# A change to a kernel

A Trainium2 kernel in Tile for eight cores. Each change is traced through the code before it is run; then its result is given, and at the end why.

## The inputs

From the reference program:

~~~python
D_MODEL = 1024
BATCH = 1
SEQ = 512
DEPTH = 1
GDN_H = 4
GDN_DK = 128
GDN_DV = 128
GDN_W = GDN_H * GDN_DV
CONV_W = 4
CHUNK = 64
SB_H = 4
SB_D = 128
SB_W = SB_H * SB_D
Q_BLOCK = 128
MEM_H = 4
MEM_D = 128
MEM_W = MEM_H * MEM_D
N_MEM = 256
N_BRANCH = 3
D_FF = 4 * D_MODEL
EPS = 1e-6
IN_SIZES = (3 * GDN_W, GDN_W, GDN_H, GDN_H, 3 * SB_W, MEM_W, N_BRANCH * D_MODEL)
D_IN = sum(IN_SIZES)
kernel_name = "hybrid_gdn_stickbreak_memxattn_gated_merge"
_drawn_inputs = setup_float32
def setup_float32(seed: int = 0) -> dict:
    key = jax.random.key(0)
    ks = jax.random.split(key, 24)
    f32 = jnp.float32
    nrm = lambda k, shape, scale: jax.random.normal(k, shape, f32) * scale
    gain = lambda k, n: 1.0 + 0.02 * jax.random.normal(k, (DEPTH, n), f32)
    dt = jnp.exp(jax.random.uniform(ks[5], (DEPTH, GDN_H), f32, np.log(1e-3), np.log(1e-1)))
    return {
        "x": nrm(ks[0], (BATCH, SEQ, D_MODEL), 1.0),
        "mem": nrm(ks[1], (BATCH, N_MEM, D_MODEL), 1.0),
        "norm1_g": gain(ks[2], D_MODEL),
        "w_in": nrm(ks[3], (DEPTH, D_MODEL, D_IN), D_MODEL ** -0.5),
        "conv_w": nrm(ks[4], (DEPTH, CONV_W, 3 * GDN_W), CONV_W ** -0.5),
        "a_log": jnp.log(jax.random.uniform(ks[6], (DEPTH, GDN_H), f32, 1.0, 16.0)),
        "dt_bias": jnp.log(jnp.expm1(dt)),
        "gdn_norm_g": gain(ks[7], GDN_DV),
        "sb_q_norm_g": gain(ks[8], SB_D),
        "sb_k_norm_g": gain(ks[9], SB_D),
        "mem_norm_g": gain(ks[10], D_MODEL),
        "w_mem_kv": nrm(ks[11], (DEPTH, D_MODEL, 2 * MEM_W), D_MODEL ** -0.5),
        "mem_q_norm_g": gain(ks[12], MEM_D),
        "mem_k_norm_g": gain(ks[13], MEM_D),
        "w_br_gdn": nrm(ks[14], (DEPTH, GDN_W, D_MODEL), GDN_W ** -0.5),
        "w_br_sb": nrm(ks[15], (DEPTH, SB_W, D_MODEL), SB_W ** -0.5),
        "w_br_mem": nrm(ks[16], (DEPTH, MEM_W, D_MODEL), MEM_W ** -0.5),
        "w_o": nrm(ks[17], (DEPTH, D_MODEL, D_MODEL), D_MODEL ** -0.5),
        "norm2_g": gain(ks[18], D_MODEL),
        "w_up": nrm(ks[19], (DEPTH, D_MODEL, D_FF), D_MODEL ** -0.5),
        "w_down": nrm(ks[20], (DEPTH, D_FF, D_MODEL), D_FF ** -0.5),
    }
def setup_float32(seed=0):
    import zlib
    import numpy as np
    out = dict(_drawn_inputs(seed))
    spreads = {}
    factors = {'norm1_g': 4.036,
     'gdn_norm_g': 21.83,
     'sb_q_norm_g': 32.046,
     'sb_k_norm_g': 27.096,
     'mem_norm_g': 8.0,
     'mem_q_norm_g': 8.0,
     'mem_k_norm_g': 8.0,
     'norm2_g': 12.304}
    for name, (base, spread) in spreads.items():
        noise = np.random.default_rng([zlib.crc32(name.encode()), seed]).standard_normal(out[name].shape)
        drawn = base * np.exp(spread * noise) if base else spread * noise
        out[name] = __import__('jax').numpy.asarray(drawn.astype(out[name].dtype))
    for name, factor in factors.items():
        out[name] = (out[name] * factor).astype(out[name].dtype)
    return out
def setup_inputs():
    return {k: jnp.asarray(v).astype(jnp.bfloat16) for k, v in setup_float32(0).items()}
~~~

## The kernel

This version passes the check below. Parts that the changes do not touch are left out, as marked.

~~~python
from contextlib import ExitStack
from concourse import mybir
import concourse.bass as bass
BF = mybir.dt.bfloat16
F32 = mybir.dt.float32
A = mybir.ActivationFunctionType
ALU = mybir.AluOpType
EPS = 1e-6
CORES = ("core_a", "core_b", "hbm")
GROUPS = [list(range(8))]
def input_shard_spec():
    col = (None, None, CORES)
    return {
        "w_br_gdn": col,
        "w_br_sb": col,
        "w_br_mem": col,
        "w_o": col,
        "w_up": col,
        "w_down": (None, CORES, None),
    }
def kernel(tc, ins, outs):
    nc = tc.nc
    V, S, G, T = nc.vector, nc.scalar, nc.gpsimd, nc.tensor
# ... lines 24 to 28 left out
    ds = bass.ds
    I = lambda r: getattr(r, "ins", r)
# ... lines 31 to 46 left out
    ):
        def sb(shape, dt, name, tag=None):
            return P.tile(shape, dt, name=name, tag=tag or name)
        def tmp(n, dt, name):
            kind = "b" if dt == BF else "f"
            size = 512 if n > 256 else 256
            t_ = W.tile([128, size], dt, name=name, tag=f"{kind}{size}")
            return t_[:, 0:n]
        def tmp4(dt, name):
            return tmp(512, dt, name).rearrange("p (c s) -> p c s", c=4)
        def acc():
            return PA.tile([128, 512], F32, name="acc", tag="acc")
        def aux():
            return PA.tile([128, 512], F32, name="aux", tag="aux")
        def auxb():
            return PA.tile([128, 512], BF, name="auxb", tag="aux")
        def gdn(i):
            return PB.tile([128, 512], F32, name=f"gdn{i}", tag=f"gdn{i}")
# ... lines 65 to 80 left out
        def wcol(base, name):
            t_ = sb([128, 8, 128], BF, name, tag={"wk": "t2c", "wv": "t2d", "wq": "t2e"}.get(name, name))
            nc.sync.dma_start(out=t_[:], in_=w_in[:, ds(base + h * 128, 128)].rearrange("(k p) c -> p k c", p=128))
            return t_
        onesf = sb([128, 128], F32, "onesf")
        V.memset(onesf[:], 1.0)
        warm = W.tile([128, 512], BF, name="warm", tag="b512")
# ... lines 88 to 98 left out
        def sel(out_, in_, pattern, op, base, cm):
            G.affine_select(out=out_, in_=in_, pattern=pattern, compare_op=op, fill=0.0, base=base, channel_multiplier=cm)
        ident = sb([128, 128], BF, "ident")
# ... lines 102 to 104 left out
        triub = sb([128, 128], BF, "triub")
# ... lines 106 to 111 left out
        for n, m in enumerate((1, 2, 4, 8, 16, 32, 64)):
# ... lines 113 to 118 left out
            else:
                t_ = W.tile([128, 64], BF, name=f"bdt{m}", tag="bdt", bufs=2)
# ... lines 121 to 125 left out
        def colvec(src, n, name):
            t_ = sb([128, n], BF, name)
            nc.sync.dma_start(out=t_[:], in_=src.rearrange("(k p) -> p k", p=128))
            return t_
        wskv = sb([128, 8, 2, 128], BF, "wskv")
        wqq = sb([128, 8, 2, 128], BF, "wqq")
        wmkv = sb([128, 8, 2, 128], BF, "wmkv")
        wg = sb([128, 8, 3, 128], BF, "wg")
        def wpart(dst, src, off):
            nc.sync.dma_start(out=dst, in_=src[:, ds(off, 128)].rearrange("(k p) c -> p k c", p=128))
# ... lines 136 to 145 left out
        wq = wcol(0, "wq")
        skg = colvec(ins["sb_k_norm_g"][0], 1, "skg")
        sqg = colvec(ins["sb_q_norm_g"][0], 1, "sqg")
        mqg = colvec(ins["mem_q_norm_g"][0], 1, "mqg")
        gng = colvec(ins["gdn_norm_g"][0], 1, "gng")
        n2g = sb([128, 1], BF, "n2g")
        nc.sync.dma_start(out=n2g[:], in_=ins["norm2_g"][0, ds(pid * 128, 128)].unsqueeze(1))
        mkg = colvec(ins["mem_k_norm_g"][0], 1, "mkg")
        wpart(wg[:, :, 2, :], w_in, 4104 + 2 * 1024 + pid * 128)
        wz = wcol(1536, "wz")
# ... lines 156 to 160 left out
        held = sb([1, 2], BF, "held")
        def hold_loads(i, t_, fn):
            gate_ = nc.sync.dma_start(out=held[:, i:i + 1], in_=t_[0:1, 0:1])
            with tc.issue_after(I(gate_)):
                fn()
        def mid_loads():
            for i in (1, 0):
                wpart(wg[:, :, i, :], w_in, 4104 + i * 1024 + pid * 128)
            nc.sync.dma_start(out=xo[:], in_=x[:, ds(pid * 128, 128)].rearrange("(t p) c -> p t c", p=128))
            for t_, nm in zip(wbr, ("w_br_gdn", "w_br_sb", "w_br_mem")):
                nc.sync.dma_start(out=t_[:], in_=ins[nm][0].rearrange("(k p) c -> p k c", p=128))
            nc.sync.dma_start(out=wo[:], in_=ins["w_o"][0].rearrange("(k p) c -> p k c", p=128))
        def end_loads():
            for i in range(4):
                nc.sync.dma_start(out=wup[:, 2 * i:2 * i + 2, :], in_=ins["w_up"][0][i * 256:(i + 1) * 256, :].rearrange("(k p) c -> p k c", p=128))
            for i in range(4):
                nc.sync.dma_start(out=wdn[:, i, :], in_=ins["w_down"][0][i * 128:(i + 1) * 128, :])
        sh = {n: sb(v_[0], v_[1], n) for n, v_ in shared_shapes.items() if v_}
        cc = ctx.enter_context(tc.collective(replica_groups=GROUPS, shared_outs=[t_[:] for t_ in sh.values()], sems=len(shared_shapes)))
        sh.update(skn=sh["x1a0"], svn=sh["x1a1"], mkvn=sh["mixa0"])
        AG = "R p f -> S p R f"
        def bcast(name, src, pat=AG, kind="repeat"):
            s_ = cc.sems[sid[name]]
            inc = cc.remote_dma_broadcast_einops(sh[name][:], src, remote_sem=s_, **{kind: pat})
            cc.wait_inc(s_, inc, acquire=[sh[name][:]])
        def rstd(dst, src, eps=None):
            S.activation(dst, src, A.Ln, bias=epst[:, 0:1])
            return S.activation(dst, dst, A.Exp, scale=-0.5)
        class Norm:
            def __init__(self, src, t, gb, dT, nm, both_v=False):
                self.src, self.t, self.gb, self.dT, self.nm, self.both_v = src, t, gb, dT, nm, both_v
            def load(self):
                t = self.t
                self.ssq = sb([128, 1], F32, f"{self.nm}ssq{t}")
                junk = W.tile([128, 1024], BF, name="junk", tag="junk", bufs=1)
                self.xg = W.tile([128, 1024], BF, name="xg", tag="xg", bufs=2)
                S.activation(junk[:], self.src[:, t, :], A.Square, scale=1.0 / 32, accum_out=self.ssq[:])
                V.tensor_mul(self.xg[:], self.src[:, t, :], self.gb[:])
                rstd(self.ssq[:], self.ssq[:])
                self.dg = sb([128, 128], BF, f"{self.nm}dg{t}")
                V.tensor_scalar(self.dg[:], ident[:], self.ssq[:], None, op0=ALU.mult)
            def trans(self, banks):
                self.ps = banks
                for hf in range(2):
                    for k in range(4):
                        kk_ = hf * 4 + k
                        T.matmul(self.ps[hf][:, k * 128:(k + 1) * 128], lhsT=self.xg[:, kk_ * 128:(kk_ + 1) * 128], rhs=self.dg[:], start=True, stop=True)
            def evac(self):
                t = self.t
                for hf in range(2):
                    o_ = self.dT[:, hf * 4:hf * 4 + 4, t * 128:(t + 1) * 128]
                    i_ = self.ps[hf][:].rearrange("p (k s) -> p k s", k=4)
                    if hf or self.both_v:
                        self.last_v = V.tensor_copy(o_, i_)
                    else:
                        self.last_s = S.copy(o_, i_)
        def proj(ps, w, rhs, n):
            for k in range(8):
                mm = T.matmul(ps, lhsT=w[:, k, :], rhs=rhs[:, k, :], start=(k == 0), stop=(k == 7))
            return mm
        hT = sb([128, 8, 512], BF, "hT")
# ... lines 222 to 225 left out
        def tile_proj(t):
            ts = slice(t * 128, (t + 1) * 128)
            for k in range(8):
                T.matmul(abv[:, t, :], lhsT=hT[:, k, ts], rhs=wab[:, k, :], start=(t == 0 and k == 0), stop=(t == 3 and k == 7), skip_group_check=True)
            for k in range(8):
                T.matmul(kps[:, ts], lhsT=wk[:, k, :], rhs=hT[:, k, ts], start=(t == 0 and k == 0), stop=(t == 3 and k == 7), skip_group_check=True)
        ET = mybir.EngineType
        with tc.manual_schedule(engines={ET.PE, ET.Activation, ET.DVE}):
# ... lines 234 to 248 left out
            tile_proj(3)
        def ownv(a):
            return a.rearrange("p (i two) -> p i two", two=2)[:, :, ds(par, 1)].squeeze(2)
        after_start = ExitStack()
        after_start.enter_context(tc.issue_after(I(xn[3].last_s)))
        after_start.enter_context(tc.issue_after(I(xn[3].last_v)))
        dw = sb([128, 3, 4, 128], BF, "dw", tag="t3")
        cwf = sb([128, 3, 4], F32, "cwf")
# ... lines 257 to 259 left out
        hTo = sb([128, 8, 256], BF, "hTo")
        G.tensor_copy(hTo[:].unsqueeze(3), hT[:].rearrange("p k (i two) -> p k i two", two=2)[:, :, :, ds(par, 1)])
        mn = Norm(mt, 0, mgb, sb([128, 8, 128], BF, "mT"), "m")
        mn.xg = W.tile([128, 1024], BF, name="xg", tag="xg", bufs=2)
# ... lines 264 to 271 left out
        hp = tc.high_priority
        last_tanh = []
        tbl = []
        def after_tanh(fn):
            if not tbl:
                with ExitStack() as es:
                    for lt in last_tanh:
                        es.enter_context(tc.issue_after(I(lt)))
                    tbl.append(S.preload_act_table_set("natural_log_exp_and_others"))
            with tc.issue_after(I(tbl[0])):
                return fn()
        def flat(a):
            return a[:].rearrange("p c s -> p (c s)")
        def bc(col):
            return col.unsqueeze(2).to_broadcast([128, 4, 128])
        def silu2(ps, n, name):
            th = tmp(n, BF, name + "th")
            with tc.issue_after(I(lnsp)):
                last_tanh.append(S.activation(th, ps, A.Tanh, scale=0.5))
            o = sb([128, n], BF, name + "o")
            V.scalar_tensor_tensor(o[:], th, 1.0, ps, op0=ALU.add, op1=ALU.mult)
            return o
        def silu2e(ps, n, name):
            sg = tmp(n, F32, name + "sg")
            S.activation(sg, ps, A.Exp, scale=-1.0)
            V.tensor_scalar(sg, sg, 1e30, None, op0=ALU.min)
            after_tanh(lambda: S.activation(sg, sg, A.Ln, bias=1.0))
            S.activation(sg, sg, A.Exp, scale=-1.0)
            o = sb([128, n], BF, name + "o")
            V.scalar_tensor_tensor(o[:], sg, 2.0, ps, op0=ALU.mult, op1=ALU.mult)
            return o
        def conv_pre(ps, name, own=False):
            pre = W.tile([128, 520], BF, name=name + "pre", tag="pre", bufs=2)
            V.memset(pre[:, 0:3], 0.0)
            S.copy(pre[:, ds(3 - par, 512)] if own else pre[:, 3:515], ps)
            return pre
        def conv_mm(cp, pre, i, j, own=False):
            if own:
                view = pre[:, 0:516].rearrange("p (i two) -> p i two", two=2)
                T.matmul(cp[:, 0:256], lhsT=dw[:, i, j, :], rhs=view[:, j // 2:j // 2 + 256, j % 2], start=(j == 0), stop=(j == 3))
            else:
                T.matmul(cp[:], lhsT=dw[:, i, j, :], rhs=pre[:, j:j + 512], start=(j == 0), stop=(j == 3))
        def rstd2(ap):
            with hp():
                G.tensor_scalar(ap, ap, EPS, None, op0=ALU.add)
                G.tensor_tensor(ap, ap, mhalf[:, 0:1].to_broadcast(list(ap.shape)), op=ALU.pow)
        def to_T(pt, blks, gain, name):
            n = len(blks)
            for i, b in enumerate(blks):
                T.transpose(pt[:, i * 128:(i + 1) * 128], b, ident[:])
            o = sb([128, n * 128], BF, name)
            S.activation(o[:], pt[:, 0:n * 128], A.Copy, scale=gain)
            return o
        R = {"ln": [], "late": [], "fin": False}
        def accb():
            return PA.tile([128, 512], BF, name="accb", tag="acc")
        def sumsq(blks, name):
            ssq = sb([128, len(blks)], F32, name)
            for n, b in enumerate(blks):
                jk = tmp(128, BF, "jk")
                S.activation(jk, b, A.Square, scale=128 ** -0.5, accum_out=ssq[:, n:n + 1])
            return ssq
        def gate(i, bank=None):
            gp = acc() if bank is None else gdn(bank)
            for k in range(8):
                T.matmul(gp[:], lhsT=wg[:, k, i, :], rhs=hT[:, k, :], start=(k == 0), stop=(k == 7))
                if k < 7:
                    yield
            gt = sb([128, 512], F32, f"gate{i}", tag=("wz", "mt", "wmkv")[i])
            gpv = gp[:].rearrange("p (i two) -> p two i", two=2)
            gtv = gt[:].rearrange("p (two i) -> p two i", two=2)
            def evac():
                with ExitStack() as es:
                    for l_ in R["ln"]:
                        es.enter_context(tc.issue_after(I(l_)))
                    S.activation(gtv, gpv, A.Tanh, scale=0.5)
                R[f"gate{i}"] = gt
            if R["fin"]:
                evac()
            else:
                R["late"].append(evac)
            yield
        pend = []
        def later(n, fn):
            pend.append([n, fn])
        def tick():
            due = [p_ for p_ in pend if p_[0] <= 0]
            pend[:] = [p_ for p_ in pend if p_[0] > 0]
            for p_ in pend:
                p_[0] -= 1
            for _, fn in due:
                fn()
        mixp = [None, None]
        def branch(n, i):
            for p in range(2):
                yp = aux()
                for hh in range(4):
                    R["last_mm"] = T.matmul(yp[:, 0:256], lhsT=wbr[i][:, hh, :], rhs=sh[f"rcv{i}"][:, 2 * hh + p, :], start=(hh == 0), stop=(hh == 3))
                    if hh == 1:
                        yield
                gy = sb([128, 256], F32, f"gy{i}{p}", tag="BM%d" % (1 << (2 * i + p)))
                gt = R[f"gate{i}"][:, p * 256:(p + 1) * 256]
                V.scalar_tensor_tensor(gy[:], gt, 1.0, yp[:, 0:256], op0=ALU.add, op1=ALU.mult)
                if n:
                    dst = sb([128, 256], F32, f"mx{i}{p}", tag=("BM64", "LW")[p]) if n == 1 else sb([128, 256], BF, f"mx{i}{p}")
                    V.tensor_add(dst[:], gy[:], mixp[p][:])
                    mixp[p] = dst
                else:
                    mixp[p] = gy
                if n == 2:
                    bcast(f"mixa{p}", mixp[p][:])
                yield
        def fillers():
            def silu_chain(ps, n, name, done, o4=4, o5=5, eng=V):
                sg = tmp(n, F32, name + "sg")
                o = sb([128, n], BF, name + "o")
                later(0, lambda: S.activation(sg, ps, A.Exp, scale=-1.0))
                later(1, lambda: eng.tensor_scalar(sg, sg, 1e30, None, op0=ALU.min))
                later(2, lambda: R["ln"].append(S.activation(sg, sg, A.Ln, bias=1.0)))
                later(3, lambda: S.activation(sg, sg, A.Exp, scale=-1.0))
                later(o4, lambda: V.scalar_tensor_tensor(o[:], sg, 2.0, ps, op0=ALU.mult, op1=ALU.mult))
                later(o5, lambda: done(o))
# ... lines 394 to 399 left out
            def m_sq():
                junk = W.tile([128, 1024], BF, name="junk", tag="junk", bufs=1)
                S.activation(junk[:], mt[:, 0, :], A.Square, scale=1.0 / 32, accum_out=mn.ssq[:])
# ... lines 403 to 415 left out
            sko = sb([128, 256], BF, "sko")
            mask_p(8)
            def send_k():
                V.tensor_mul(sko[:].rearrange("p (t c) -> p t c", t=2), kvv[:, :, 0, :], kss[:].unsqueeze(2).to_broadcast([128, 2, 128]))
                bcast("skn", sko[:])
                rstd2(mn.ssq[:])
                mn.dg = sb([128, 128], BF, "mdg")
                G.tensor_scalar(mn.dg[:], ident[:], mn.ssq[:], None, op0=ALU.mult)
                G.tensor_tensor(rb[:], sse[:], mhalf[:, 0:1].to_broadcast([128, 4]), op=ALU.pow)
                mask_p(16)
                bcast("svn", svo[:])
                hold_loads(0, sko, mid_loads)
            later(5, send_k)
            yield
            cp = acc()
            for j in range(4):
                conv_mm(cp, vpre, 2, j)
                if j < 3:
                    yield
            silu_chain(cp[:], 512, "v", lambda o: R.__setitem__("vs", o), 6, 6)
            later(4, lambda: (V.tensor_mul(beg[:], pcol[:], egc), V.tensor_mul(kv_[:, :, 0, :], kp, bc(beg[:]))))
            later(8, lambda: V.tensor_mul(kde[:], kp, bc(eg2)))
            yield
            qqp = aux()
            for t in range(2):
                for k in range(8):
                    T.matmul(qqp[:, t * 256:(t + 1) * 256], lhsT=hTo[:, k, t * 128:(t + 1) * 128], rhs=wqq[:, k].rearrange("p i c -> p (i c)"), start=(k == 0), stop=(k == 7))
                    if k % 2 and not (t and k == 7):
                        yield
            qqv = qqp[:].rearrange("p (b c) -> p b c", c=128)
            qq = sb([128, 4, 128], BF, "qq")
            qss_ = sb([128, 4], F32, "qqss")
            def qq_sq(bs):
                for b in bs:
                    jk = tmp(128, BF, "jk")
                    S.activation(jk, qqv[:, b, :], A.Square, scale=128 ** -0.5, accum_out=qss_[:, b:b + 1])
            def qq_pow():
                qq_sq(range(4))
                rstd2(qss_[:])
                mask_p(32)
                mask_p(64)
            def qq_mul():
                V.tensor_mul(qq[:], qqv, qss_[:].unsqueeze(2).to_broadcast([128, 4, 128]))
                for j in range(4):
                    G.tensor_scalar(dw[:, 0, j, :], ident[:], cwf[:, 0, j:j + 1], None, op0=ALU.mult)
                R["eA"] = sb([128, 4, 128], BF, "eA")
                G.tensor_mul(R["eA"][:], E[:], triub[:].unsqueeze(1).to_broadcast([128, 4, 128]))
                R["qq"] = qq
            later(0, qq_pow)
            later(4, qq_mul)
            yield
            pt = accb()
            vs = R["vs"]
            for c in range(4):
                T.transpose(pt[:, c * 128:(c + 1) * 128], vs[:, c * 128:(c + 1) * 128], ident[:])
            pv_ = pt[:].rearrange("p (c s) -> p c s", c=4)
            def kv_v():
                V.scalar_tensor_tensor(rb[:], rb[:], 0.5, beta[:], op0=ALU.mult, op1=ALU.mult)
                V.tensor_mul(kv_[:, :, 1, :], pv_, bc(rb[:]))
            later(1, kv_v)
            yield
            mT = mn.dT
            bk = []
            for hf in range(2):
                pt = acc()
                bk.append(pt)
                for k in range(4):
                    kk_ = hf * 4 + k
                    T.matmul(pt[:, k * 128:(k + 1) * 128], lhsT=mn.xg[:, kk_ * 128:(kk_ + 1) * 128], rhs=mn.dg[:], start=True, stop=True)
                if not hf:
                    S.copy(mT[:, 0:4, :], bk[0][:].rearrange("p (k s) -> p k s", k=4))
                yield
            later(1, lambda: V.tensor_copy(mT[:, 4:8, :], bk[1][:].rearrange("p (k s) -> p k s", k=4)))
            gsc = sb([128, 2], F32, "gsc")
            gkf = sb([128, 2], F32, "gkf")
            qps = acc()
            for k in range(4):
                T.matmul(qps[:], lhsT=wq[:, k, :], rhs=hT[:, k, :], start=(k == 0), stop=False)
                if k == 1:
                    V.tensor_scalar(gsc[:, 0:1], sqg[:], 128 ** -0.5, None, op0=ALU.mult)
                    V.tensor_scalar(gsc[:, 1:2], mqg[:], 128 ** -0.5, None, op0=ALU.mult)
                    V.tensor_copy(gkf[:, 0:1], skg[:])
                    V.tensor_copy(gkf[:, 1:2], mkg[:])
                yield
            skr = lambda t: sh["skn"][:, ds(2 * h + t // 2, 1), (t % 2) * 128:(t % 2) * 128 + 128].squeeze(1)
            svr = lambda t: sh["svn"][:, ds(2 * h + t // 2, 1), (t % 2) * 128:(t % 2) * 128 + 128].squeeze(1)
            mkr = lambda t, i: sh["mkvn"][:, ds(2 * h + t, 1), i * 128:(i + 1) * 128].squeeze(1)
            qq = R["qq"]
            sqT = to_T(auxb(), [qq[:, 0, :], qq[:, 2, :]], gsc[:, 0:1], "sqT")
            yield
            skT = to_T(auxb(), [skr(t) for t in range(4)], gkf[:, 0:1], "skT")
            yield
            mkp = acc()
            for k in range(4):
                T.matmul(mkp[:, 0:256], lhsT=mT[:, k, :], rhs=wmkv[:, k].rearrange("p i c -> p (i c)"), start=(k == 0), stop=False)
                if k == 1:
                    yield
# ... lines 513 to 519 left out
            def mk_sq():
                jk = tmp(128, BF, "jk")
                S.activation(jk, mkp[:, 0:128], A.Square, scale=128 ** -0.5, accum_out=mss[:])
                S.copy(mko[:, 128:256], mkp[:, 128:256])
                rstd2(mss[:])
            def mk_send():
                V.tensor_scalar(mko[:, 0:128], mkp[:, 0:128], mss[:], None, op0=ALU.mult)
                bcast("mkvn", mko[:])
                hold_loads(1, mko, end_loads)
            later(0, mk_sq)
            later(2, mk_send)
            yield
            offs = [(0, 0, 256), (0, 256, 192), (1, 0, 128), (1, 128, 64)]
            fo_ = [0, 256, 448, 576]
            aw = sb([128, 640], F32, "aw")
# ... lines 535 to 539 left out
            def sb_step(b, step):
                _, f0, n = halves[b]
                z, fs = zps[b][:, 0:n], slice(f0, f0 + n)
                if step == 0:
                    S.activation(ew[:, fs], z, A.Abs)
                elif step == 1:
                    S.activation(ew[:, fs], ew[:, fs], A.Exp, scale=-1.0)
                elif step == 2:
                    R["ln"].append(S.activation(ew[:, fs], ew[:, fs], A.Ln, bias=1.0))
                elif step == 3:
                    V.scalar_tensor_tensor(aw[:, fs], z, 0.0, ew[:, fs], op0=ALU.min, op1=ALU.subtract)
                elif step == 4:
                    V.tensor_sub(Lw[:, fs], aw[:, fs], z)
                    for t in (0, 1) if b == 0 else (2, 3):
                        G.tensor_mul(Lw[:, fo_[t]:fo_[t] + 64], Lw[:, fo_[t]:fo_[t] + 64], mo[:])
                    R[f"Lw{b}"] = Lw
            for t, (b, o, n) in enumerate(offs):
                T.matmul(zps[b][:, o:o + n], lhsT=skT[:, t * 128:(t + 1) * 128], rhs=sqT[:, 64 * t:256], start=True, stop=True)
                if t == 1:
                    for k in range(5):
                        later(k, lambda k=k: sb_step(0, k))
                    yield
            for k in range(5):
                later(k + 1, lambda k=k: sb_step(1, k))
            yield
            for k in range(4, 8):
                T.matmul(qps[:], lhsT=wq[:, k, :], rhs=hT[:, k, :], start=False, stop=(k == 7))
                if k < 7:
                    yield
            qpre = conv_pre(qps[:], "q", own=True)
            yield
            qmT = to_T(accb(), [qq[:, 1, :], qq[:, 3, :]], gsc[:, 1:2], "qmT")
            yield
            kmT = to_T(accb(), [mkr(t, 0) for t in range(2)], gkf[:, 1:2], "kmT")
            yield
            scp = acc()
            for t in range(2):
                T.matmul(scp[:, t * 256:(t + 1) * 256], lhsT=qmT[:, t * 128:(t + 1) * 128], rhs=kmT[:], start=True, stop=True)
# ... lines 578 to 580 left out
            def sm0():
                V.tensor_reduce(out=nmx[:], in_=scp[:].rearrange("p (t m) -> p t m", t=2), axis=mybir.AxisListType.X, op=ALU.max)
                V.tensor_scalar(nmx[:], nmx[:], -1.0, None, op0=ALU.mult)
            def sm1(t):
                S.activation(pe[:, t, :], scp[:, t * 256:(t + 1) * 256], A.Exp, bias=nmx[:, t:t + 1], accum_out=dn[:, t:t + 1])
            def sm2():
                V.reciprocal(dn[:], dn[:])
                for t in range(2):
                    V.tensor_scalar(pe[:, t, :], pe[:, t, :], dn[:, t:t + 1], None, op0=ALU.mult)
                R["pe"] = pe
            later(0, sm0)
            later(1, lambda: sm1(0))
            later(2, lambda: sm1(1))
            later(3, sm2)
            yield
            cp2 = gdn(0)
            for j in range(4):
                conv_mm(cp2, qpre, 0, j, own=True)
                if j == 1:
                    yield
            def q_done(o):
                R["qs"] = o
                R["qd"] = sb([128, 256], BF, "qd")
                V.tensor_mul(R["qd"][:], o[:], egB[:])
                R["qss"] = sb([128, 256], BF, "qss")
                S.activation(R["qss"][:], o[:], A.Square, scale=(128 * EPS) ** 0.5)
            silu_chain(cp2[:, 0:256], 256, "q", q_done)
            yield
            zp = acc()
            for k in range(8):
                T.matmul(zp[:, 0:256], lhsT=wz[:, k, :], rhs=hTo[:, k, :], start=(k == 0), stop=(k == 7))
                if k % 2 and k < 7:
                    yield
            gnh = sb([128, 1], F32, "gnh")
            G.tensor_scalar(gnh[:], gng[:], 0.5, None, op0=ALU.mult)
            def z_done(o):
                R["zgg"] = sb([128, 256], F32, "zgg")
                G.tensor_scalar(R["zgg"][:], o[:], gnh[:], None, op0=ALU.mult)
            silu_chain(zp[:, 0:256], 256, "z", z_done)
            yield
            bps = [aux(), aux()]
            Lw0, Lw1 = R["Lw0"], R["Lw1"]
            for t, (b, o, n) in enumerate(offs):
                T.matmul(bps[b][:, o:o + n], lhsT=tril[:], rhs=Lw[:, fo_[t]:fo_[t] + n], start=(t in (0, 2)), stop=False, skip_group_check=True)
            yield
            for t, (b, o, n) in enumerate(offs):
# ... lines 627 to 630 left out
            def att_step(b, step):
                _, f0, n = halves[b]
                fs = slice(f0, f0 + n)
                if step == 0:
                    V.tensor_add(aw[:, fs], aw[:, fs], bps[b][:, 0:n])
                else:
                    S.activation(att[:, fs], aw[:, fs], A.Exp)
                    for t in (0, 1) if b == 0 else (2, 3):
                        G.tensor_mul(att[:, fo_[t]:fo_[t] + 64], att[:, fo_[t]:fo_[t] + 64], mo[:])
                    R[f"att{b}"] = att
            later(0, lambda: att_step(0, 0))
            later(1, lambda: (att_step(0, 1), att_step(1, 0)))
            later(2, lambda: att_step(1, 1))
            yield
            g1 = gate(1)
            pp = accb()[:].rearrange("p (m q) -> p m q", m=2)
            pe = R["pe"]
            for t in range(2):
                for m in range(2):
                    T.transpose(pp[:, m, t * 128:(t + 1) * 128], pe[:, t, m * 128:(m + 1) * 128], ident[:])
            peT = sb([128, 2, 256], BF, "peT")
            V.tensor_copy(peT[:], pp)
            yield
            extra(2)
            kq = gdn(1)
            qs = R["qs"]
            for c in range(4):
                T.matmul(kq[:, c * 64:(c + 1) * 64], lhsT=ks[:, c * 128:(c + 1) * 128], rhs=qs[:, c * 64:(c + 1) * 64], start=True, stop=True)
            R["AT"] = sb([128, 256], BF, "AT")
            V.tensor_mul(R["AT"][:], kq[:, 0:256], ownv(flat(R["eA"])))
            yield
            next(g1)
            yield
            mop = aux()
            for m in range(2):
                T.matmul(mop[:, 0:256], lhsT=mkr(m, 1), rhs=peT[:, m, :], start=(m == 0), stop=(m == 1))
            sendm = sb([128, 256], BF, "sendm")
            V.tensor_copy(sendm[:], mop[:, 0:256])
# ... lines 669 to 672 left out
            for t in range(4):
                n = 256 - 64 * t
                T.matmul(sop[:, 64 * t:256], lhsT=svr(t), rhs=att[:, fo_[t]:fo_[t] + n], start=(t == 0), stop=(t == 3), skip_group_check=True)
            sends = sb([128, 256], BF, "sends")
            V.tensor_copy(sends[:], sop[:, 0:256])
            bcast("rcv1", sends[:])
            yield
            for _ in g1:
                yield
            xop = auxb()
            for t in range(4):
                T.transpose(xop[:, t * 128:(t + 1) * 128], xo[:, t, :], ident[:])
            xoT = sb([128, 512], F32, "xoT", tag="t2c")
            V.tensor_copy(xoT[:].rearrange("p (two i) -> p two i", two=2), xop[:].rearrange("p (i two) -> p two i", two=2))
            n2f = sb([128, 1], F32, "n2f")
            V.tensor_copy(n2f[:], n2g[:])
            R["xoT"], R["n2f"] = xoT, n2f
            yield
            for _ in range(2):
                next(spare, None)
                yield
            yield from branch(0, 1)
            for _ in spare:
                yield
            yield from branch(1, 2)
            yield from branch(2, 0)
        stream = fillers()
        def spare_units():
            yield from gate(2, 2)
            yield from gate(0, 0)
        spare = spare_units()
        def extra(n):
            for _ in range(n):
                next(spare, None)
        def fill(n):
            for _ in range(n):
                if next(stream, "end") == "end":
                    while pend:
                        tick()
                    return
                tick()
# ... lines 714 to 733 left out
            beta = sb([128, 4], F32, "beta")
            last_tanh.append(S.activation(beta[:], bcol[:], A.Tanh, scale=0.5))
        fill(5)
        with hp():
# ... lines 738 to 744 left out
            GB = gdn(3)
# ... lines 746 to 755 left out
            E = sb([128, 4, 128], BF, "E")
            R["e"] = S.activation(E[:], dD, A.Exp, scale=-1.0)
            tbl.append(S.preload_act_table_set("natural_log_exp_and_others"))
        kv_ = sb([128, 4, 2, 128], BF, "kv_", tag="t2d")
        rb = sb([128, 4], F32, "rb")
        fill(3)
        with hp():
# ... lines 763 to 774 left out
            LW = sb([128, 4, 128], BF, "LW")
            BM = {m: sb([128, 4, 128], BF, f"BM{m}") for m in (1, 2, 4, 8, 16, 32, 64)}
            def mask(m, s):
                cs = slice(2 * s, 2 * s + 2)
                return V.tensor_mul(BM[m][:, cs, :], LW[:, cs, :], lm[m].unsqueeze(1).to_broadcast([128, 2, 128]))
            for c in range(4):
                V.scalar_tensor_tensor(LW[:, c, :], kk[:, c * 128:(c + 1) * 128], pcol[:, c:c + 1], E[:, c, :], op0=ALU.mult, op1=ALU.mult)
                if c % 2:
                    mask(1, c // 2)
            def mask_p(m):
                return G.tensor_mul(BM[m][:], LW[:], lm[m].unsqueeze(1).to_broadcast([128, 4, 128]))
            mask_p(4)
        egB = sb([128, 256], BF, "egB")
# ... lines 788 to 797 left out
        TT, TM = [None, None], [None, None]
        ib = ident[:].unsqueeze(1).to_broadcast([128, 2, 128])
        Wn = [None, None]
        def inv_y(m, s):
            with hp():
                pY = gdn(2 if m == 1 and s else 0)
                if m == 1:
                    for c in range(2):
                        T.matmul(pY[:, c * 128:(c + 1) * 128], lhsT=BM[1][:, 2 * s + c, :], rhs=ident[:], start=True, stop=True)
                    TT[s] = W.tile([128, 2, 128], BF, name="TT", tag=f"TT{s}", bufs=2)
                    TM[s] = W.tile([128, 2, 128], BF, name="TM", tag=f"TM{s}", bufs=2)
# ... lines 809 to 819 left out
                Wn[s] = W.tile([128, 2, 128], BF, name="Wn", tag=f"Wn{s}", bufs=2)
# ... lines 821 to 824 left out
        def inv_x(m, s):
            with hp():
                nTT = W.tile([128, 2, 128], BF, name="TT", tag=f"TT{s}", bufs=2)
                nTM = W.tile([128, 2, 128], BF, name="TM", tag=f"TM{s}", bufs=2) if m < 64 else None
# ... lines 829 to 839 left out
            def copy_tm():
                if m < 64:
                    S.copy(flat(nTM), pX[:, 256:512])
            return copy_tm
        steps = [(inv_y, 1)] + [(f_, m) for m in (2, 4, 8, 16, 32, 64) for f_ in (inv_y, inv_x)]
        for k in range(len(steps)):
# ... lines 846 to 850 left out
            elif k > 1:
                f_, m = steps[k - 1]
                late_ops.append(f_(m, 1))
            for fn in late_ops:
                if fn:
                    fn()
            extra(2 if k == 5 else 0)
            fill((2, 2, 4, 3, 3)[k] if k < 5 else 2)
            extra(2 if k == 12 else 0)
        def TTc(c):
            return TT[c // 2][:, c % 2, :]
        uw = sb([128, 4, 2, 128], BF, "uw", tag="t2e")
        nw = sb([128, 4, 128], BF, "nw")
        inv_x(64, 1)
        for s in range(2):
            with hp():
                p_ = gdn(1 + 2 * s)
                for c in range(2):
# ... lines 869 to 874 left out
                if s:
                    V.tensor_copy(o_, p_[:])
                    S.mul(on, pn[:, 0:256], -1.0)
                else:
                    S.copy(o_, p_[:])
                    V.tensor_scalar(on, pn[:, 0:256], -1.0, None, op0=ALU.mult)
            if not s:
                extra(1)
                fill(1)
        fill(2)
        nPT = sb([128, 2, 128], BF, "nPT")
        with hp():
            p_ = gdn(1)
            for c in range(2):
                T.matmul(p_[:, c * 128:(c + 1) * 128], lhsT=uw[:, c + 1, 0, :], rhs=kde[:, c + 1, :], start=True, stop=True)
# ... lines 890 to 893 left out
        for c in range(4):
            with hp():
# ... lines 896 to 909 left out
                if c:
                    pv = gdn(1)
                    T.matmul(pv[:, 0:128], lhsT=TTc(c), rhs=kv_[:, c, 1, :], start=True, stop=False)
                    T.matmul(pv[:, 0:128], lhsT=nw[:, c, :], rhs=st_bf[c][:], start=False, stop=True)
                    v_ = sb([128, 128], BF, f"vn{c}")
                    S.copy(v_[:], pv[:, 0:128])
                    vn.append(v_[:])
            fill(3)
            extra((0, 1, 0, 0)[c])
        fill(3)
        sendg = sb([128, 256], BF, "sendg")
        qd, qss, AT, zgg = R["qd"], R["qss"], R["AT"], R["zgg"]
        def fin_gdn(chunks, bank):
            lo, n = chunks[0] * 64, len(chunks) * 64
            with hp():
                oT = gdn(bank)
                for i, c in enumerate(chunks):
                    cs, o_ = slice(c * 64, (c + 1) * 64), oT[:, i * 64:(i + 1) * 64]
# ... lines 928 to 946 left out
                fill(2)
        bcast("rcv0", sendg[:])
        R["fin"] = True
        for fn in reversed(R["late"]):
            fn()
        fill(1000)
        pe_order.__exit__(None, None, None)
# ... lines 954 to 959 left out
        def keep_warm(after, n):
            with tc.issue_after(I(after)):
                wp = aux()
                for _ in range(n):
                    T.matmul(wp[:], lhsT=wo[:, 0, :], rhs=wup[:, 0, :], start=True, stop=True)
# ... lines 965 to 985 left out
        def bank():
            nb[0] += 1
            return banks[nb[0] % 5]()
# ... lines 989 to 1006 left out
        V.tensor_reduce(out=rs2[:], in_=sh["sqa"][:].rearrange("p r t -> p t r"), axis=mybir.AxisListType.X, op=ALU.add)
# ... lines 1008 to 1025 left out
        def reduce(t):
            fp = aux()
            for r in range(8):
                T.matmul(fp[:, 0:128], lhsT=ident[:], rhs=sh[f"prt{t}"][:, r, :], start=(r == 0), stop=(r == 7))
            fo = sb([128, 128], BF, f"fo{t}")
            V.tensor_add(fo[:], fp[:, 0:128], x1t[:, t * 128:(t + 1) * 128])
            bcast(f"fin{t}", fo[:])
            nc.sync.dma_start(out=outv[t // 2, (t % 2) * 128:(t % 2) * 128 + 128, :], in_=sh[f"fin{t}"][:].rearrange("p r f -> p (r f)"))
# ... lines 1034 to 1047 left out
~~~

## The check

Each version is built for the chip and then run in the instruction-level simulator with its race detector on. The run must end, and the outputs must be finite and agree with the reference within bounds. A version can fail by a data race, a semaphore race, a deadlock, NaN or inf, wrong values, a read of memory that it has not written, or a refusal by the build. The simulator fills memory that was never written with NaN and refuses most reads of bytes that still belong to an earlier tile. Tile gives a tile its slot at its first write; tiles of one tag take their slots in the order in which the code first writes them, while other ready work may be reordered; a deadlock over slots is found when the kernel is built.

## Change 1, to the kernel above

~~~diff
--- before.py
+++ after.py
@@ -422,7 +422,8 @@
                 mn.dg = sb([128, 128], BF, "mdg")
                 G.tensor_scalar(mn.dg[:], ident[:], mn.ssq[:], None, op0=ALU.mult)
                 G.tensor_tensor(rb[:], sse[:], mhalf[:, 0:1].to_broadcast([128, 4]), op=ALU.pow)
-                mask_p(16)
+                for m_ in (16, 32, 64):
+                    mask_p(m_)
                 bcast("svn", svo[:])
                 hold_loads(0, sko, mid_loads)
             later(5, send_k)
@@ -436,43 +437,41 @@
             later(4, lambda: (V.tensor_mul(beg[:], pcol[:], egc), V.tensor_mul(kv_[:, :, 0, :], kp, bc(beg[:]))))
             later(8, lambda: V.tensor_mul(kde[:], kp, bc(eg2)))
             yield
-            qqp = aux()
-            for t in range(2):
-                for k in range(8):
-                    T.matmul(qqp[:, t * 256:(t + 1) * 256], lhsT=hTo[:, k, t * 128:(t + 1) * 128], rhs=wqq[:, k].rearrange("p i c -> p (i c)"), start=(k == 0), stop=(k == 7))
-                    if k % 2 and not (t and k == 7):
-                        yield
-            qqv = qqp[:].rearrange("p (b c) -> p b c", c=128)
-            qq = sb([128, 4, 128], BF, "qq")
-            qss_ = sb([128, 4], F32, "qqss")
-            def qq_sq(bs):
-                for b in bs:
-                    jk = tmp(128, BF, "jk")
-                    S.activation(jk, qqv[:, b, :], A.Square, scale=128 ** -0.5, accum_out=qss_[:, b:b + 1])
-            def qq_pow():
-                qq_sq(range(4))
-                rstd2(qss_[:])
-                mask_p(32)
-                mask_p(64)
-            def qq_mul():
-                V.tensor_mul(qq[:], qqv, qss_[:].unsqueeze(2).to_broadcast([128, 4, 128]))
+            def dw_q():
                 for j in range(4):
-                    G.tensor_scalar(dw[:, 0, j, :], ident[:], cwf[:, 0, j:j + 1], None, op0=ALU.mult)
-                R["eA"] = sb([128, 4, 128], BF, "eA")
-                G.tensor_mul(R["eA"][:], E[:], triub[:].unsqueeze(1).to_broadcast([128, 4, 128]))
-                R["qq"] = qq
-            later(0, qq_pow)
-            later(4, qq_mul)
-            yield
-            pt = accb()
-            vs = R["vs"]
-            for c in range(4):
-                T.transpose(pt[:, c * 128:(c + 1) * 128], vs[:, c * 128:(c + 1) * 128], ident[:])
-            pv_ = pt[:].rearrange("p (c s) -> p c s", c=4)
-            def kv_v():
-                V.scalar_tensor_tensor(rb[:], rb[:], 0.5, beta[:], op0=ALU.mult, op1=ALU.mult)
-                V.tensor_mul(kv_[:, :, 1, :], pv_, bc(rb[:]))
-            later(1, kv_v)
+                    S.activation(dw[:, 0, j, :], ident[:], A.Copy, scale=cwf[:, 0, j:j + 1])
+            later(3, dw_q)
+            gsc = sb([128, 2], F32, "gsc")
+            gkf = sb([128, 2], F32, "gkf")
+            qps = acc()
+            for k in range(8):
+                T.matmul(qps[:], lhsT=wq[:, k, :], rhs=hT[:, k, :], start=(k == 0), stop=(k == 7))
+                if k == 1:
+                    V.tensor_scalar(gsc[:, 0:1], sqg[:], 128 ** -0.5, None, op0=ALU.mult)
+                    V.tensor_scalar(gsc[:, 1:2], mqg[:], 128 ** -0.5, None, op0=ALU.mult)
+                    V.tensor_copy(gkf[:, 0:1], skg[:])
+                    V.tensor_copy(gkf[:, 1:2], mkg[:])
+                if k < 7:
+                    yield
+            qpre = conv_pre(qps[:], "q", own=True)
+            yield
+            cp2 = gdn(2)
+            for j in range(4):
+                conv_mm(cp2, qpre, 0, j, own=True)
+                if j == 1:
+                    yield
+            def q_done(o):
+                R["qs"] = o
+            def q_more():
+                o = R["qs"]
+                R["qd"] = sb([128, 256], BF, "qd")
+                G.tensor_mul(R["qd"][:], o[:], egB[:])
+                R["qss"] = sb([128, 256], BF, "qss")
+                with hp():
+                    G.tensor_scalar(R["qss"][:], o[:], 128 * EPS, None, op0=ALU.mult)
+                    G.tensor_mul(R["qss"][:], R["qss"][:], o[:])
+            R["q_more"] = q_more
+            silu_chain(cp2[:, 0:256], 256, "q", q_done)
             yield
             mT = mn.dT
             bk = []
@@ -486,25 +485,13 @@
                     S.copy(mT[:, 0:4, :], bk[0][:].rearrange("p (k s) -> p k s", k=4))
                 yield
             later(1, lambda: V.tensor_copy(mT[:, 4:8, :], bk[1][:].rearrange("p (k s) -> p k s", k=4)))
-            gsc = sb([128, 2], F32, "gsc")
-            gkf = sb([128, 2], F32, "gkf")
-            qps = acc()
-            for k in range(4):
-                T.matmul(qps[:], lhsT=wq[:, k, :], rhs=hT[:, k, :], start=(k == 0), stop=False)
-                if k == 1:
-                    V.tensor_scalar(gsc[:, 0:1], sqg[:], 128 ** -0.5, None, op0=ALU.mult)
-                    V.tensor_scalar(gsc[:, 1:2], mqg[:], 128 ** -0.5, None, op0=ALU.mult)
-                    V.tensor_copy(gkf[:, 0:1], skg[:])
-                    V.tensor_copy(gkf[:, 1:2], mkg[:])
-                yield
-            skr = lambda t: sh["skn"][:, ds(2 * h + t // 2, 1), (t % 2) * 128:(t % 2) * 128 + 128].squeeze(1)
-            svr = lambda t: sh["svn"][:, ds(2 * h + t // 2, 1), (t % 2) * 128:(t % 2) * 128 + 128].squeeze(1)
-            mkr = lambda t, i: sh["mkvn"][:, ds(2 * h + t, 1), i * 128:(i + 1) * 128].squeeze(1)
-            qq = R["qq"]
-            sqT = to_T(auxb(), [qq[:, 0, :], qq[:, 2, :]], gsc[:, 0:1], "sqT")
-            yield
-            skT = to_T(auxb(), [skr(t) for t in range(4)], gkf[:, 0:1], "skT")
-            yield
+            qqp = aux()
+            def qq_half(t):
+                for k in range(8):
+                    T.matmul(qqp[:, t * 256:(t + 1) * 256], lhsT=hTo[:, k, t * 128:(t + 1) * 128], rhs=wqq[:, k].rearrange("p i c -> p (i c)"), start=(k == 0), stop=(k == 7))
+                    if k % 2 and not (t and k == 7):
+                        yield
+            yield from qq_half(0)
             mkp = acc()
             for k in range(4):
                 T.matmul(mkp[:, 0:256], lhsT=mT[:, k, :], rhs=wmkv[:, k].rearrange("p i c -> p (i c)"), start=(k == 0), stop=False)
@@ -528,6 +515,63 @@
                 hold_loads(1, mko, end_loads)
             later(0, mk_sq)
             later(2, mk_send)
+            yield
+            yield from qq_half(1)
+            qqv = qqp[:].rearrange("p (b c) -> p b c", c=128)
+            qq = sb([128, 4, 128], BF, "qq")
+            qss_ = sb([128, 4], F32, "qqss")
+            def qq_sq(bs):
+                for b in bs:
+                    jk = tmp(128, BF, "jk")
+                    S.activation(jk, qqv[:, b, :], A.Square, scale=128 ** -0.5, accum_out=qss_[:, b:b + 1])
+            def qq_pow():
+                qq_sq(range(4))
+                rstd2(qss_[:])
+                R["eA"] = sb([128, 4, 128], BF, "eA")
+                G.tensor_mul(R["eA"][:], E[:], triub[:].unsqueeze(1).to_broadcast([128, 4, 128]))
+                R["q_more"]()
+            def qq_mul():
+                V.tensor_mul(qq[:], qqv, qss_[:].unsqueeze(2).to_broadcast([128, 4, 128]))
+                R["qq"] = qq
+            later(0, qq_pow)
+            later(4, qq_mul)
+            yield
+            pt = accb()
+            vs = R["vs"]
+            for c in range(4):
+                T.transpose(pt[:, c * 128:(c + 1) * 128], vs[:, c * 128:(c + 1) * 128], ident[:])
+            pv_ = pt[:].rearrange("p (c s) -> p c s", c=4)
+            def kv_v():
+                V.scalar_tensor_tensor(rb[:], rb[:], 0.5, beta[:], op0=ALU.mult, op1=ALU.mult)
+                V.tensor_mul(kv_[:, :, 1, :], pv_, bc(rb[:]))
+            later(1, kv_v)
+            yield
+            zp = acc()
+            for k in range(8):
+                T.matmul(zp[:, 0:256], lhsT=wz[:, k, :], rhs=hTo[:, k, :], start=(k == 0), stop=(k == 7))
+                if k % 2 and k < 7:
+                    yield
+            gnh = sb([128, 1], F32, "gnh")
+            G.tensor_scalar(gnh[:], gng[:], 0.5, None, op0=ALU.mult)
+            def z_done(o):
+                R["zgg"] = sb([128, 256], F32, "zgg")
+                V.tensor_scalar(R["zgg"][:], o[:], gnh[:], None, op0=ALU.mult)
+            silu_chain(zp[:, 0:256], 256, "z", z_done)
+            yield
+            qq = R["qq"]
+            skr = lambda t: sh["skn"][:, ds(2 * h + t // 2, 1), (t % 2) * 128:(t % 2) * 128 + 128].squeeze(1)
+            svr = lambda t: sh["svn"][:, ds(2 * h + t // 2, 1), (t % 2) * 128:(t % 2) * 128 + 128].squeeze(1)
+            mkr = lambda t, i: sh["mkvn"][:, ds(2 * h + t, 1), i * 128:(i + 1) * 128].squeeze(1)
+            sqT = to_T(auxb(), [qq[:, 0, :], qq[:, 2, :]], gsc[:, 0:1], "sqT")
+            yield
+            skT = to_T(auxb(), [skr(t) for t in range(4)], gkf[:, 0:1], "skT")
+            yield
+            kq = gdn(2)
+            qs = R["qs"]
+            for c in range(4):
+                T.matmul(kq[:, c * 64:(c + 1) * 64], lhsT=ks[:, c * 128:(c + 1) * 128], rhs=qs[:, c * 64:(c + 1) * 64], start=True, stop=True)
+            R["AT"] = sb([128, 256], BF, "AT")
+            V.tensor_mul(R["AT"][:], kq[:, 0:256], ownv(flat(R["eA"])))
             yield
             offs = [(0, 0, 256), (0, 256, 192), (1, 0, 128), (1, 128, 64)]
             fo_ = [0, 256, 448, 576]
@@ -562,12 +606,6 @@
             for k in range(5):
                 later(k + 1, lambda k=k: sb_step(1, k))
             yield
-            for k in range(4, 8):
-                T.matmul(qps[:], lhsT=wq[:, k, :], rhs=hT[:, k, :], start=False, stop=(k == 7))
-                if k < 7:
-                    yield
-            qpre = conv_pre(qps[:], "q", own=True)
-            yield
             qmT = to_T(accb(), [qq[:, 1, :], qq[:, 3, :]], gsc[:, 1:2], "qmT")
             yield
             kmT = to_T(accb(), [mkr(t, 0) for t in range(2)], gkf[:, 1:2], "kmT")
@@ -593,31 +631,9 @@
             later(2, lambda: sm1(1))
             later(3, sm2)
             yield
-            cp2 = gdn(0)
-            for j in range(4):
-                conv_mm(cp2, qpre, 0, j, own=True)
-                if j == 1:
-                    yield
-            def q_done(o):
-                R["qs"] = o
-                R["qd"] = sb([128, 256], BF, "qd")
-                V.tensor_mul(R["qd"][:], o[:], egB[:])
-                R["qss"] = sb([128, 256], BF, "qss")
-                S.activation(R["qss"][:], o[:], A.Square, scale=(128 * EPS) ** 0.5)
-            silu_chain(cp2[:, 0:256], 256, "q", q_done)
-            yield
-            zp = acc()
-            for k in range(8):
-                T.matmul(zp[:, 0:256], lhsT=wz[:, k, :], rhs=hTo[:, k, :], start=(k == 0), stop=(k == 7))
-                if k % 2 and k < 7:
-                    yield
-            gnh = sb([128, 1], F32, "gnh")
-            G.tensor_scalar(gnh[:], gng[:], 0.5, None, op0=ALU.mult)
-            def z_done(o):
-                R["zgg"] = sb([128, 256], F32, "zgg")
-                G.tensor_scalar(R["zgg"][:], o[:], gnh[:], None, op0=ALU.mult)
-            silu_chain(zp[:, 0:256], 256, "z", z_done)
-            yield
+            for _ in range(3):
+                next(spare, None)
+                yield
             bps = [aux(), aux()]
             Lw0, Lw1 = R["Lw0"], R["Lw1"]
             for t, (b, o, n) in enumerate(offs):
@@ -642,7 +658,6 @@
             later(1, lambda: (att_step(0, 1), att_step(1, 0)))
             later(2, lambda: att_step(1, 1))
             yield
-            g1 = gate(1)
             pp = accb()[:].rearrange("p (m q) -> p m q", m=2)
             pe = R["pe"]
             for t in range(2):
@@ -650,16 +665,6 @@
                     T.transpose(pp[:, m, t * 128:(t + 1) * 128], pe[:, t, m * 128:(m + 1) * 128], ident[:])
             peT = sb([128, 2, 256], BF, "peT")
             V.tensor_copy(peT[:], pp)
-            yield
-            extra(2)
-            kq = gdn(1)
-            qs = R["qs"]
-            for c in range(4):
-                T.matmul(kq[:, c * 64:(c + 1) * 64], lhsT=ks[:, c * 128:(c + 1) * 128], rhs=qs[:, c * 64:(c + 1) * 64], start=True, stop=True)
-            R["AT"] = sb([128, 256], BF, "AT")
-            V.tensor_mul(R["AT"][:], kq[:, 0:256], ownv(flat(R["eA"])))
-            yield
-            next(g1)
             yield
             mop = aux()
             for m in range(2):
@@ -677,7 +682,9 @@
             V.tensor_copy(sends[:], sop[:, 0:256])
             bcast("rcv1", sends[:])
             yield
-            for _ in g1:
+            for _ in spare:
+                yield
+            for _ in gate(0):
                 yield
             xop = auxb()
             for t in range(4):
@@ -688,18 +695,14 @@
             V.tensor_copy(n2f[:], n2g[:])
             R["xoT"], R["n2f"] = xoT, n2f
             yield
-            for _ in range(2):
-                next(spare, None)
-                yield
+            yield
             yield from branch(0, 1)
-            for _ in spare:
-                yield
             yield from branch(1, 2)
             yield from branch(2, 0)
         stream = fillers()
         def spare_units():
+            yield from gate(1, 0)
             yield from gate(2, 2)
-            yield from gate(0, 0)
         spare = spare_units()
         def extra(n):
             for _ in range(n):
@@ -854,9 +857,7 @@
             for fn in late_ops:
                 if fn:
                     fn()
-            extra(2 if k == 5 else 0)
             fill((2, 2, 4, 3, 3)[k] if k < 5 else 2)
-            extra(2 if k == 12 else 0)
         def TTc(c):
             return TT[c // 2][:, c % 2, :]
         uw = sb([128, 4, 2, 128], BF, "uw", tag="t2e")
@@ -879,9 +880,9 @@
                     S.copy(o_, p_[:])
                     V.tensor_scalar(on, pn[:, 0:256], -1.0, None, op0=ALU.mult)
             if not s:
-                extra(1)
                 fill(1)
         fill(2)
+        extra(2)
         nPT = sb([128, 2, 128], BF, "nPT")
         with hp():
             p_ = gdn(1)
@@ -915,7 +916,7 @@
                     S.copy(v_[:], pv[:, 0:128])
                     vn.append(v_[:])
             fill(3)
-            extra((0, 1, 0, 0)[c])
+            extra(2)
         fill(3)
         sendg = sb([128, 256], BF, "sendg")
         qd, qss, AT, zgg = R["qd"], R["qss"], R["AT"], R["zgg"]
@@ -947,7 +948,7 @@
                 fill(2)
         bcast("rcv0", sendg[:])
         R["fin"] = True
-        for fn in reversed(R["late"]):
+        for fn in R["late"]:
             fn()
         fill(1000)
         pe_order.__exit__(None, None, None)
~~~

### Trace

1. The diff, hunk by hunk.
   - `send_k`: `mask_p(16)` becomes 16, 32, 64 (tags BM32 and BM64, source `LW`).
   - After the v convolution: `qqp`, `qq_pow` and `kv_v` move out. `dw_q` on ScalarE, all eight `qps` matmuls, `qpre`, `cp2 = gdn(2)` and `q_more` move in.
   - `mT` to `mkp`: four `qps` matmuls and `sqT`/`skT` go; `qq_half(0)` comes in on aux.
   - After `mk_send`: `qq_half(1)`, `qq_pow`/`qq_mul`, `pt`/`kv_v`, `zp`, `sqT`, `skT`, and `kq = gdn(2)`.
   - Old `qps`, `cp2`, `zp`, `g1` and `kq` blocks go; three spare units come in; `gate(0)` goes on an acc bank.
   - `spare_units`: gate 1 on gdn0, then gate 2 on gdn2.
   - `extra` calls move; the late list runs forward.

2. Masks. `mask_p` reads `LW`, and `mask_p(8)` already runs in the filler body before `send_k` is registered, so `LW` is bound. Masks 32 and 64 used to come from `qq_pow`; they now run in `send_k`, earlier than before. `BM32` and `BM64` are reused only by `gy` and `mx` in `branch`, far later. This closes.

3. Counting. Call m the unit that registers `send_k`. `later(n)` runs n ticks after its registering unit. The v convolution yields at m+1 to m+3, and `silu_chain` registers at m+4. The `qps` loop yields for k=0..6, so m+5 to m+11; `conv_pre` ends m+12.
   `dw_q` is registered at m+5 and runs at m+8. `conv_mm(cp2, qpre, 0, j, own=True)` starts at m+13. So `dw[:, 0]` is written first. `S.activation(..., A.Copy, scale=cwf[:, 0, j:j + 1])` has a [128,1] fp32 scale in SBUF, which the Trainium skill allows for ScalarE.

4. acc order: `cp`, `qps`, `bk0`, `bk1`, `mkp`, `pt`, `zp`. The last reader of `cp` is `later(6)`, at m+10, and `bk0` is written at m+15. `qps` is read out at m+12, before `bk1` at m+16. `bk0` is copied in its own unit; `bk1` at m+18; `mkp` comes at m+21. `pt` follows `bk1`; `zp` follows `mkp`, whose last reader is `mk_send`. Each of these releases is traced before the next claimant, even with two slots.

5. Does `qqp`, held across `mkp`, block aux? It runs from m+17 to `qq_mul`. The next aux claims printed are `sqT` and `skT`, after `qq_mul`. With e extra yields in the left-out lines 513 to 519, `qq_pow` is registered at m+26+e and `qq_mul` runs at m+30+e. `pt` is m+27+e, `zp` takes m+28+e to m+31+e, and `qq = R["qq"]` is evaluated at m+32+e. The key exists by then.

6. `q_more`. `silu_chain` for q registers at m+14, so `q_done` sets `R["qs"]` at m+19; `q_more` runs at m+26+e. `egB` is bound right after `mask_p(4)`, before the steps loop. The GpSimd operands `o`, `egB`, `qss`, `E` and `triub` are all SBUF, so the no-PSUM rule of the Trainium skill (PSUM) is kept. The value 128·EPS·o·o equals the old square with `scale=(128 * EPS) ** 0.5`, with one more bf16 rounding on an eps term. The two Pool instructions on `qss` are a read after write; every partition is read by the core that wrote it, and Tile adds the semaphore.

7. `zgg` moves from GpSimd to VectorE with SBUF operands; legal. `R["AT"]` is set at m+34+e and `zgg` at m+36+e. In the version before, they came at about m+42+e and m+43+e. The line `qd, qss, AT, zgg = R["qd"], ...` therefore finds them earlier than before.

8. `kv_v` moves the other way: from m+14 to m+28+e. Who reads `kv_[:, :, 1, :]` first? The printed reader is `rhs=kv_[:, c, 1, :]` in the c loop. The `uw` matmuls, whose lines 869 to 874 are left out, may read it earlier.
   Printed fills: 5+3, then 2+2+4+3+3, then eight of 2, which gives 38 units before `uw` and 41 before `nPT`; the printed c=1 read comes after 44. Lines 394 to 415 (the size of m) and possible fills in 788 to 797 are left out. `mask_p` is defined after eight units, so m is at least 9 and `kv_v` is at unit 37+e or later. The margin is thin and cannot be settled from the printed lines. If it were missed, the result would be a read of unwritten bytes.

9. Gates on gdn banks. A gate's `gp` stays claimed until its `evac`, which runs in the late list unless `R["fin"]` is set. Would a later `gdn(0)` claim precede that evacuation? The first `extra(2)` now stands after both `uw` passes and `fill(2)`, beyond every `inv_y` claim of gdn0. The printed claims after it are `gdn(1)` for `nPT` and `pv`. Lines 896 to 909 and the banks passed to `fin_gdn` are left out; no printed line claims gdn0 there.

10. gdn2. `kq` is at m+34+e, and the stream's own spare units come later, at m+40+e. `extra` gives 2 before `nPT` and 2 per c, so eight by c=2; gate 2 begins with the ninth `next`, after c=3 if no stream unit helps. By then the printed fills reach 53. The version before needed m+43+e within the units run before its `R["zgg"]` read, printed as 56, so m+34+e falls about nine units before that. Hence `kq` precedes gate 2 in the trace. `cp2` on gdn2 is released by its silu chain, which needs no later matmul.

11. Late list. Gate 1 is complete after eight `next` calls, and `extra` alone gives ten; its `evac` is therefore in the list. Gate 2 is finished by `for _ in spare`, and gate 0 by `for _ in gate(0)`; each evacuates through the list or at once. `branch(0, 1)` reads `R["gate1"]` after at least eight gate-0 units plus a yield, no earlier than about m+58+e, against m+57+e before. Forward order changes no data dependency: each `evac` reads its own gate's bank and is issued after `R["ln"]`. Tags wz, mt and wmkv have their last readers traced before the `gt` writes.

12. Broadcasts stay in the order skn, svn, mkvn, then rcv. `mko` is sent before `kmT` reads `mkr`. `hold_loads(1, mko, end_loads)` now precedes reads of `wqq` and `wz`; any shared tag waits for all accessors, and those matmuls do not wait for these weights.

13. Weighing. No printed line shows a certain fault. The riskiest new access is the late write of `kv_[:, :, 1, :]`, a possible unwritten read; the only printed reader, c=1 in the c loop, comes after 44 units, which leaves room only for small m. Second is gate 1 holding gdn0, a possible slot deadlock, closed as far as printed by `extra(2)` standing after the inverse and the `uw` passes. The forecast is a narrow pass.

Verdict before the run: it passes the check (chance of passing: 52 in 100).

### Result

The version passed the check.

## Why change 1 passed

A near version read memory that it had not written, or went out of bounds:

~~~text
concourse.bass_interp.WorkerFailure: Worker process crashed during simulation: 3 (exit code 1)
Worker 3 raised RuntimeError: Attempt to read data for sbuf tensor BM32_516 (id: 118) accessed memory that's uninitialized
~~~

From that version to this one:

~~~diff
--- before.py
+++ after.py
@@ -423,5 +423,6 @@
                 G.tensor_scalar(mn.dg[:], ident[:], mn.ssq[:], None, op0=ALU.mult)
                 G.tensor_tensor(rb[:], sse[:], mhalf[:, 0:1].to_broadcast([128, 4]), op=ALU.pow)
-                mask_p(16)
+                for m_ in (16, 32, 64):
+                    mask_p(m_)
                 bcast("svn", svo[:])
                 hold_loads(0, sko, mid_loads)
@@ -527,8 +528,6 @@
                 qq_sq(range(4))
                 rstd2(qss_[:])
-                mask_p(32)
                 R["eA"] = sb([128, 4, 128], BF, "eA")
                 G.tensor_mul(R["eA"][:], E[:], triub[:].unsqueeze(1).to_broadcast([128, 4, 128]))
-                mask_p(64)
                 R["q_more"]()
             def qq_mul():
~~~

The break would come most easily at the masks of the inverse. `mask_p` writes `BM[m]` on Pool, and the schedule orders a read behind a write only if the code writes that call first.

Units are counted from the one, m, that registers `send_k`. `mask_p` is bound after `fill(5)` and `fill(3)`, and the filler calls `mask_p(8)` in unit m, so m is at least 9. `inv_y` for 32 and 64 stands at k=9 and k=11. The printed fills give 30 and 34 units before those steps (8 + 14 + four or six times 2).

The change moves `qq_pow` from m+12 to at least m+26, which is unit 35 or later. The near version left `mask_p(32)` and `mask_p(64)` there. Its run stopped on `BM32` read uninitialized; the reader is likely `inv_y(32)`, part of whose body is left out, and the `BM64` read was not reached.

Here `for m_ in (16, 32, 64): mask_p(m_)` runs in `send_k`, at m+5. From unit 9 that is unit 14, 16 printed units before k=9. In the kernel before the change, `qq_pow` at m+12 was early enough.

The rule that a read needs earlier written bytes comes from the check and the message.

On a chip. No chip run of this version is shown, and a pass in the simulator leaves that open.

The trace in hindsight. The forecast was right. It rested on step 8's unit count and the gate banks of steps 9 and 10; the real risk was only brushed. Step 2 saw that the masks "now run in `send_k`, earlier than before" and closed without counting when the inverse reads them, though step 8's own fills give 30 and 34 units.

Step 11 is false: "no earlier than about m+58+e, against m+57+e before". Counting the same yields in both versions, `branch(0, 1)` starts at least two units later than before, not one.

Steps 8 and 9 left open lines that are not printed. The pass settles in the simulator that `kv_[:, :, 1, :]` is written in time, and at the build that gate 1 on gdn0 causes no slot deadlock. Neither doubt is a fault of the passing version.

To carry over. When a deferred callback moves to a later unit of an interleaved stream, list every write inside it, unrelated ones such as masks included, and count each against the unit where its first reader is issued.
